# A change to a kernel

A Trainium2 kernel in Tile. Each change is traced through the code before it is run; then its result is given, and at the end why.

## The inputs

From the reference program:

~~~python
D_MODEL = 1024
BATCH = 1
SEQ = 512
DEPTH = 1
HEAD_DIM = 64
MIX_WIDTH = D_MODEL
A_HEADS = (MIX_WIDTH // 2) // HEAD_DIM
A_KV_HEADS = 2
A_GROUP = A_HEADS // A_KV_HEADS
B_HEADS = (MIX_WIDTH // 2) // HEAD_DIM
WINDOW = 128
BLOCK = 128
D_FF = 4 * D_MODEL
EPS = 1e-6
A_Q_W = A_HEADS * HEAD_DIM
A_KV_W = A_KV_HEADS * HEAD_DIM
B_W = B_HEADS * HEAD_DIM
IN_SPLITS = tuple(np.cumsum([A_Q_W, A_KV_W, A_KV_W, B_W, B_W, B_W]).tolist())
IN_WIDTH = A_Q_W + 2 * A_KV_W + 3 * B_W + B_HEADS
GRID_W = 64
CTX_LEN = 256
MIX_WIDTH_2 = D_MODEL
POOL_WIDTH = MIX_WIDTH_2 // 2
N_POOL_GROUPS = 4
POOL_GROUP_DIM = POOL_WIDTH // N_POOL_GROUPS
POOL_WINDOWS = (2, 4, 8, 16)
ATTN_WIDTH = MIX_WIDTH_2 - POOL_WIDTH
N_HEADS = 8
HEAD_DIM_2 = ATTN_WIDTH // N_HEADS
NA_KH = 8
NA_KW = 16
NA_QB = 16
NA_KB = 32
NA_NCB = GRID_W // NA_QB
D_FF_2 = 4 * D_MODEL
N_MOD = 6
_drawn_inputs = setup_inputs
def setup_inputs(seed=0):
    out = dict(first_inputs(seed))
    for name, value in second_inputs(seed + 1).items():
        if name != "x":
            out[name + "_2"] = value
    return out
def setup_inputs(seed=0):
    import zlib
    import numpy as np
    out = dict(_drawn_inputs(seed))
    spreads = {}
    factors = {'attn_norm_g': 4.817,
     'q_norm_a': 8.0,
     'k_norm_a': 8.0,
     'q_norm_b': 8.0,
     'k_norm_b': 8.0,
     'mlp_norm_g': 3.333,
     'ctx_2': 3.126,
     'b_mod_2': 3.074,
     'g_pre_mix_2': 16.209,
     'g_post_mix_2': 26.472,
     'g_post_mlp_2': 25.096,
     'pool_scale_2': 23.256,
     'rpb_2': 200.0,
     'sink_logits': 60.426,
     'c_ctx_2': 3.772,
     'g_pre_mlp_2': 7.008}
    for name, (base, spread) in spreads.items():
        noise = np.random.default_rng([zlib.crc32(name.encode()), seed]).standard_normal(out[name].shape)
        drawn = base * np.exp(spread * noise) if base else spread * noise
        out[name] = __import__('jax').numpy.asarray(drawn.astype(out[name].dtype))
    for name, factor in factors.items():
        out[name] = (out[name] * factor).astype(out[name].dtype)
    return out
~~~

## The kernel

This version passes the check below. Parts that the changes do not touch are left out, as marked.

~~~python
import numpy as np
from contextlib import ExitStack, nullcontext
import concourse.bass as bass
import concourse.tile as tile
from concourse import mybir
from concourse.masks import make_identity
F32 = mybir.dt.float32
F32R = mybir.dt.float32r
AF = mybir.ActivationFunctionType
ALU = mybir.AluOpType
AX = mybir.AxisListType
PSUM = bass.MemoryType.PSUM
DRAM = bass.MemoryType.DRAM
P = 128
SEQ = 512
D = 1024
NT = SEQ // P
KC = D // P
FF = 4 * D
NJ = FF // P
# ... lines 21 to 28 left out
C_TRI = 384
# ... lines 30 to 34 left out
def shape_constants():
# ... lines 36 to 44 left out
    c[:, C_TRI:C_TRI + 896] = tri
    r = np.arange(P)
    used = r < 32
    m = r % 4
    for j, (a, val) in enumerate(((2, 1.0), (3, 1.0), (0, 1.0), (0, -1.0), (1, -1.0), (2, 1.0))):
        if j == 2:
            c[:, C_COEF + j] = used & ((m == 0) | (m == 1))
        elif j == 5:
            c[:, C_COEF + j] = used & ((m == 2) | (m == 3))
        else:
            c[:, C_COEF + j] = np.where(used & (m == a), val, 0.0)
    for g, w in enumerate(WINDOWS):
        lo = w // 2
        hi = w - 1 - lo
        t = np.arange(SEQ)
        cnt = np.clip(t + hi + 1, 0, SEQ) - np.clip(t - lo, 0, SEQ)
        ratio = (np.float32(w) / cnt.astype(np.float32)).astype(np.float32)
        c[:, C_EDGE + 16 * g:C_EDGE + 16 * g + 8] = ratio[:8]
        c[:, C_EDGE + 16 * g + 8:C_EDGE + 16 * g + 16] = ratio[-8:]
    for h in range(8):
        c[:, C_PSEL + h] = r // 4 == h
    for ty, n in enumerate((0, 1, 3)):
        i = np.arange(P) % 16
        qcol = 16 * n + i
        st = np.clip(qcol - 8, 0, 48)[:, None]
        kc = KC0[n] + np.arange(32)[None, :]
        ok = (kc >= st) & (kc < st + 16)
        c[:, C_NAM + 32 * ty:C_NAM + 32 * ty + 32] = np.where(ok, 0.0, -BIG)
    return c
RAWS = 2
KB = 3
C1 = 0
KPG = (1, 3)
NSP = 5
MORE = (0, 1)
EARLY = (2, 1)
A1 = (0, 1, 2)
XR = (3, 5, 7)
A2 = (0, 1, 5, 2, 6)
S2 = (5, 6, 7)
RB2 = 2
RBX = (1, 1)
KPS2 = (2, 0, 1, 3)
LOP = 0
OT = True
DT = False
QKB = 9
PARTS = 5
LA = 2
CA = 0.8
CB = 0.8
RA = (1.2, 1.5)
# ... lines 97 to 103 stand in the diff
SQUARES = ("m1", "m2")
TURN = "vavp"
TURNA = "vvvp"
TURNB = "vvva"
def interleave(main, filler, ratio):
    owed = 0.0
    for c in main:
        owed += ratio * c
        while owed > 0:
            f = next(filler, None)
            if f is None:
                break
            owed -= f
    for _ in filler:
        pass
class Build:
    def __init__(self, tc, a, out):
        self.tc, self.nc, self.a, self.out = tc, tc.nc, a, out
        self.last_turn = None
    def ps(self, tag, name):
        banks = self.rings[tag]
        banks.append(banks.pop(0))
        return self.psum.tile([P, 512], F32, tag=f"bank{banks[-1]}", name=name)
    def banks(self, **rings):
        self.rings = {tag: list(banks) for tag, banks in rings.items()}
    def split(self, hi, lo, src, eng=None):
        self.nc.scalar.activation(out=hi, in_=src, func=AF.Copy)
        self.last_split = (eng or self.nc.vector).tensor_tensor(out=lo, in0=src, in1=hi.bitcast(F32), op=ALU.subtract)
    def mm3(self, out, lh, ll, rh, rl, start, stop):
        mm = self.nc.tensor.matmul
        mm(out=out, lhsT=lh, rhs=rh, start=start, stop=False)
        mm(out=out, lhsT=lh, rhs=rl, start=False, stop=False)
        self.last_mm = mm(out=out, lhsT=ll, rhs=rh, start=False, stop=stop)
    def raw(self, name):
        return self.wp.tile([P, 1024], F32, tag="raw", name=name, bufs=RAWS)
    def part(self, which, name, dt=F32R, shape=(P, 1024)):
        return self.wp.tile(list(shape), dt, tag=which, name=name, bufs=PARTS)
    def weights(self, name, srcs, a, b, gain=None, eng=None):
        return self.parts(name, self.fetch(name, srcs, a, b), a, b, gain, eng)
    def fetch(self, name, srcs, a, b, rv=None):
        rv = (self.raw(name) if rv is None else rv)[:, 0:a * b].rearrange("p (a b) -> p a b", a=a)
        for o, src in srcs:
            self.nc.sync.dma_start(out=rv[:, :, o:o + src.shape[2]], in_=src)
        return rv
    def parts(self, name, rv, a, b, gain=None, eng=None, own=None):
        vh = (own[0] if own else self.part("wh", name + "h"))[:, 0:a * b].rearrange("p (a b) -> p a b", a=a)
        vl = (own[1] if own else self.part("wl", name + "l"))[:, 0:a * b].rearrange("p (a b) -> p a b", a=a)
        if gain is None:
            self.split(vh, vl, rv, eng)
# ... lines 153 to 168 left out
    def kview(self, w, k0, nk, c0, nc_):
        return w[k0 * P:(k0 + nk) * P, c0:c0 + nc_].rearrange("(k p) e -> p k e", p=P)
    def rstd(self, ss, n, width, name, r=None):
# ... lines 172 to 174 left out
        nc.gpsimd.tensor_scalar(out=ss, in0=ss, scalar1=1.0 / width, scalar2=EPS, op0=ALU.mult, op1=ALU.add)
# ... lines 176 to 189 left out
    def mod_T(self, x, cols_, quads, t, name, r=None, tiles=None):
        nc = self.nc
        xr, vtag = tiles or (self.ep.tile([P, D], F32, tag="xr", name=name + "x", bufs=2), "v")
# ... lines 193 to 197 left out
        for qd in range(2):
            pt = self.turned(xr, qd, name)
            v = self.ep.tile([P, 4, P], F32, tag=vtag, name=f"{name}v{qd}", bufs=2 if vtag == "v" else MRAW)
            for j in range(4):
# ... lines 202 to 205 left out
                else:
                    nc.vector.tensor_scalar(out=v[:, j], in0=pt[:, j], scalar1=gain, scalar2=shift, op0=ALU.mult, op1=ALU.add)
# ... lines 208 to 219 left out
    def run(self):
        tc, nc, a = self.tc, self.nc, self.a
        with ExitStack() as es:
            self.psum = es.enter_context(tc.tile_pool(name="psum", bufs=1, space=PSUM))
# ... lines 224 to 228 left out
            self.wp = es.enter_context(tc.tile_pool(name="wp", bufs=1))
# ... lines 230 to 239 left out
            with ExitStack() as ph:
                self.banks(x=(0, 1), o=(2,), t=(3, 4, 7), s=(5, 6))
                self.attention_one(ph)
            with ExitStack() as both:
                self.xc = both.enter_context(tc.tile_pool(name="xc", bufs=1, reuse_waits="tile"))
                with ExitStack() as ph:
                    self.banks(a=A1, t=(3, 4))
                    self.xp = ph.enter_context(tc.tile_pool(name="xp", bufs=1, reuse_waits="tile"))
                    self.ep = ph.enter_context(tc.tile_pool(name="ep", bufs=2, reuse_waits="tile"))
                    hxT = self.dense_one()
                with ExitStack() as ph:
                    self.banks(x=(0, 1), o=(2,), t=(3, 4), s=(5, 6, 7))
                    self.attention_two(ph, hxT)
            with ExitStack() as ph:
                self.banks(a=A2, t=(3, 4))
                self.xp = ph.enter_context(tc.tile_pool(name="xp2", bufs=1, reuse_waits="tile"))
                self.dense_two()
    def attention_one(self, ph):
        tc, nc, a = self.tc, self.nc, self.a
        tp = ph.enter_context(tc.tile_pool(name="t1", bufs=2, reuse_waits="tile"))
        cst = a["consts"]
# ... lines 261 to 265 left out
        def prob(which, name, shape, dt=F32R):
            return tp.tile(shape, dt, tag="pt" + which, name=name, bufs=3)
# ... lines 268 to 274 left out
        def part_of(c, kp, rv=None):
# ... lines 276 to 279 left out
            return self.fetch(f"w{c}_{kp}", srcs, 2, o, rv), (2, o, g[:, 2 * kp:2 * kp + 2])
        def load(c):
            tiles = []
            for kp in range(4):
                rv, (n, w, gain) = part_of(c, kp)
                tiles.append(self.parts(f"w{c}_{kp}", rv, n, w, gain, nc.gpsimd if c > C1 and kp in KPG else None))
# ... lines 286 to 288 left out
        xin = [prob("hl"[t % 2], f"xin{t}", [P, D], F32) for t in range(NT)]
# ... lines 290 to 294 left out
        for kp in range(4):
            first.append(part_of(0, kp, None if kp < 2 else prob("hl"[kp % 2], f"w0r{kp}", [P, D], F32)))
# ... lines 297 to 301 left out
        r1 = const("r1", [P, NT])
# ... lines 303 to 313 left out
        nc.sync.dma_start(out=misc[:, 24:38], in_=cst[:, C_COEF:C_COEF + 14])
        for nm in ("q_norm_a", "q_norm_b"):
            nc.gpsimd.tensor_scalar(out=gn[nm], in0=gn[nm], scalar1=0.125, scalar2=0.0, op0=ALU.mult, op1=ALU.add)
        alibi0 = const("alibi0", [P, 256])
        nc.sync.dma_start(out=alibi0, in_=cst[:, C_ALIBI:C_ALIBI + 256])
# ... lines 319 to 321 left out
        nc.sync.dma_start(out=ctmp, in_=cst[:, C_CAUS:C_CAUS + P])
        nc.vector.tensor_copy(out=causal, in_=ctmp)
        nc.vector.tensor_copy(out=identr, in_=self.ident)
        zf = const("zf", [P, NT, 8])
        def project(c, finish):
            n = sum(w for _, w in segs[c])
# ... lines 328 to 331 left out
            def part(t, kp):
                if kp == 0:
                    accs[t] = self.ps("x", f"pj{c}_{t}")
# ... lines 335 to 342 left out
            def close(t):
                s = tp.tile([P, 392], F32, tag="pj", name=f"pjs{c}_{t}", bufs=2)
# ... lines 345 to 348 left out
            turns = range(NT)
# ... lines 350 to 372 left out
            for t in turns:
# ... lines 374 to 376 left out
                if t == NT - 2 and c + 1 < len(segs):
                    yield from load(c + 1)
        def head_norm(s, nh, name):
# ... lines 380 to 383 left out
            nc.vector.tensor_reduce(out=ss[:, 0:nh], in_=sq[:, 0:w].rearrange("p (h d) -> p h d", h=nh), axis=AX.X, op=ALU.add)
# ... lines 385 to 402 left out
                nc.vector.tensor_copy(out=dl[other, cols], in_=dl[me, cols].bitcast(F32))
        def v_tiles(name):
            return [tp.tile([P, NT, P], F32R, tag="v", name=f"{name}{x}", bufs=8) for x in "hl"]
        class Pairs:
            def __init__(me, names):
                me.names, me.banks, me.n = names, {}, 0
            def put(me, t, srcs):
                for i, src in enumerate(srcs):
                    bank = i // 2
                    if t % 2 == 0 and i % 2 == 0:
                        me.banks[bank] = self.ps("t", f"{me.names}{t}_{bank}")
                    o = (i % 2) * 256 + (t % 2) * P
                    nc.tensor.transpose(out=me.banks[bank][0:src.shape[1], o:o + P], in_=src, identity=self.ident)
            def get(me, i):
                return me.banks[i // 2][:, (i % 2) * 256:(i % 2) * 256 + 256]
        qa = self.quad("qa").rearrange("p a b c -> p (a b) c")
        qa = [qa[:, h, :] for h in range(8)]
        ka = [(qk_tile(f"kah{g_}"), qk_tile(f"kal{g_}")) for g_ in range(2)]
        va = [v_tiles(f"va{g_}") for g_ in range(2)]
        def project_a(i):
            pa = Pairs(f"ta{i}")
            def finish(t, s):
                if i == 0:
                    nc.vector.tensor_tensor(out=zf[:, t, :], in0=s[:, 384:392], in1=bfor, op=ALU.add)
                qn = head_norm(s, 5, f"a{i}{t}")
                self.split(va[i][0][:, t, 0:64], va[i][1][:, t, 0:64], s[:, 320:384])
                pa.put(t, [qn[:, 0:P], qn[:, P:2 * P], qn[:, 2 * P:2 * P + 64]])
                if t % 2 == 1:
                    cols = slice((t - 1) * P, (t + 1) * P)
                    for h in range(4):
                        put_q(qa[4 * i + h], pa.get(h // 2), gn["q_norm_a"], h % 2, cols)
                    put_k(*ka[i], pa.get(2), gn["k_norm_a"], 0, cols, True)
            yield from project(i, finish)
        def project_b(i, out):
            q, k = [[qk_tile(f"{x}b{i}{y}") for y in "hl"] for x in "qk"]
            v = v_tiles(f"vb{i}")
            pb = Pairs(f"tb{i}")
            def finish(t, s):
                qn = head_norm(s, 4, f"b{i}{t}")
                self.split(v[0][:, t, :], v[1][:, t, :], s[:, 256:384])
                pb.put(t, [qn[:, j * P:(j + 1) * P] for j in range(2)])
                if t % 2 == 1:
                    cols = slice((t - 1) * P, (t + 1) * P)
                    for x, (dst, gain) in enumerate(((q, gn["q_norm_b"]), (k, gn["k_norm_b"]))):
                        src = pb.get(x)
                        ac(out=dst[0][:, cols], in_=src, func=AF.Copy, scale=gain)
                        stt(out=dst[1][:, cols], in0=src, scalar=gain, in1=dst[0][:, cols].bitcast(F32), op0=ALU.mult, op1=ALU.subtract)
            yield from project(2 + i, finish)
            out[i] = (q, k, v)
# ... lines 452 to 461 stand in the diff
            ac(out=az, in_=az, func=AF.Ln, bias=1.0)
            stt(out=zf, in0=zf, scalar=0.0, in1=az, op0=ALU.min, op1=ALU.subtract)
            lfx = prob("l", "lfx", [P, NT, P], F32)
            lfh = prob("h", "lfh", [P, 2, NT, P])
            nc.gpsimd.memset(lfx, 0.0)
            for t in range(NT):
# ... lines 468 to 473 stand in the diff
                    mm(out=cps, lhsT=lfh[:, part, t, :], rhs=trir[:, 384 - 128 * t:896 - 128 * t],
                       start=(t == 0 and part == 0), stop=(t == NT - 1 and part == 1))
            chl = prob("l", "chl", [P, 2, SEQ])
            self.split(chl[:, 0], chl[:, 1], cps)
            for dst, o in ((bq, 0), (bk, 3)):
                tmp = tp.tile([P, SEQ], F32, tag="p", name=f"btmp{o}", bufs=3)
                nc.vector.tensor_scalar(out=tmp, in0=chl[:, 0].bitcast(F32), scalar1=coef[:, o:o + 1],
                                        scalar2=coef[:, o + 2:o + 3], op0=ALU.mult, op1=ALU.add)
                stt(out=dst, in0=chl[:, 1].bitcast(F32), scalar=coef[:, o + 1:o + 2], in1=tmp, op0=ALU.mult, op1=ALU.add)
        mixT = self.mixT = []
        def weighted(o, rows, terms):
            seq = []
            for c, vh, vl, rh, rl in terms:
                seq += [(c, vh, rh), (c, vh, rl), (c, vl, rh)]
            seq.append(seq.pop(2))
            for i, (c, l, r) in enumerate(seq):
                mm(out=o[0:64, c], lhsT=l[:, rows], rhs=r, start=(i == 0), stop=(i == len(seq) - 1))
        def mixed(o, quad, pair, u):
            cols = slice(u * 256, u * 256 + 256)
            for h in range(2):
                rows = slice(64 * h, 64 * h + 64)
                self.split(quad[rows, pair, 0, cols], quad[rows, pair, 1, cols], o[0:64, h * 256:h * 256 + 256])
        def attn_a(pairs):
            prs, pths, os_ = {}, {}, {}
            def scores(pair, n):
                kh, kl = ka[pair // 2]
                c0 = 128 if n == 0 else 0
                ks = slice(max(n - 1, 0) * P, (n + 1) * P)
                qs = slice(n * P, (n + 1) * P)
                s = self.ps("s", f"sa{pair}_{n}").rearrange("p (h k) -> p h k", h=2)
                m = self.small("m", f"ma{pair}_{n}")
                den = self.small("den", f"da{pair}_{n}")
                es_ = self.small("es", f"ea{pair}_{n}")
                pr = prs[pair, n] = tp.tile([P, 2, 256], F32, tag="p", name=f"p{pair}_{n}", bufs=3)
                for h in range(2):
                    hh = 2 * pair + h
                    mm(out=s[:, h, c0:256], lhsT=qa[hh][:, qs], rhs=kh[:, ks], start=True, stop=False)
                    mm(out=s[:, h, c0:256], lhsT=qa[hh][:, qs], rhs=kl[:, ks], start=False, stop=True)
                for h in range(2):
                    hh = 2 * pair + h
                    nc.vector.tensor_tensor_reduce(
                        out=s[:, h, c0:256], in0=s[:, h, c0:256], in1=tab[:, hh, c0:256], scale=1.0,
                        scalar=sink[:, hh:hh + 1], op0=ALU.add, op1=ALU.max, accum_out=m[:, h:h + 1])
                nc.vector.tensor_scalar(out=m[:, 2:4], in0=m[:, 0:2], scalar1=-1.0, scalar2=None, op0=ALU.mult)
                for h in range(2):
                    ac(out=pr[:, h, c0:256], in_=s[:, h, c0:256], func=AF.Exp, bias=m[:, 2 + h:3 + h], accum_out=den[:, h:h + 1])
                nc.vector.tensor_tensor(out=es_[:, 0:2], in0=sink[:, 2 * pair:2 * pair + 2], in1=m[:, 0:2], op=ALU.subtract)
                ac(out=es_[:, 0:2], in_=es_[:, 0:2], func=AF.Exp)
                nc.vector.tensor_tensor(out=den[:, 0:2], in0=den[:, 0:2], in1=es_[:, 0:2], op=ALU.add)
# ... lines 523 to 525 left out
            def turn(pair, n):
                u = n // 2
                if n % 2 == 0:
                    pths[pair, u] = prob("h", f"pah{pair}{u}", [P, 2, 4, P]), prob("l", f"pal{pair}{u}", [P, 2, 4, P])
                ph_, pl_ = pths[pair, u]
                pr = prs.pop((pair, n))
                tps = self.ps("t", f"ta{pair}_{n}").rearrange("p (h b q) -> p h b q", h=2, b=2)
# ... lines 533 to 550 left out
            units = [(pair, n) for pair in pairs for n in range(NT)]
# ... lines 552 to 564 left out
        def attn_b(pair, q, k, v):
# ... lines 566 to 573 left out
            def scores(u, h, tt):
# ... lines 575 to 577 left out
                s = self.ps("s", f"sb{pair}_{t}{h}")
# ... lines 579 to 582 left out
                m = self.small("m", f"mb{pair}_{t}{h}")
                den = self.small("den", f"db{pair}_{t}{h}")
                nc.vector.tensor_reduce(out=m[:, 0:1], in_=s[:, 0:n], axis=AX.X, op=ALU.max, negate=True)
                pr = prs[u, h, tt] = tp.tile([P, SEQ], F32, tag="p", name=f"pb{pair}_{t}{h}", bufs=3)
# ... lines 587 to 589 left out
            def turn(u, h, tt):
                t = 2 * u + tt
                n = (t + 1) * P
                if tt == 0:
                    if u == 1:
                        pths[u, h] = [prob(x, f"pb{x}{pair}{u}{h}", [P, 4, 256]) for x in "hl"]
                    elif h == 0:
                        both = [prob(x, f"pb{x}{pair}{u}", [P, 2, 2, 256]) for x in "hl"]
# ... lines 598 to 601 left out
                tps = self.ps("t", f"tb{pair}_{t}{h}")
# ... lines 603 to 622 left out
            for x in range(len(units) + LA + 1):
# ... lines 624 to 630 left out
                y -= 1
                if y >= 0 and y % 2 == 1:
                    u, h, _ = units[y]
                    values(u, h)
                    yield CB * 0.8
        for _ in project_a(0):
            pass
        tab = self.gp.tile([P, 8, 256], F32, tag="g", name="alibi")
        for h in range(8):
            ac(out=tab[:, h, :], in_=alibi0, func=AF.Copy, scale=-(2.0 ** -(h + 1)))
        mixT.append(self.quad("mixT0"))
        b = {}
        gates()
        interleave(attn_a((0, 1)), project_a(1), RA[0])
        interleave(attn_a((2, 3)), project_b(0, b), RA[1])
        mixT.append(self.quad("mixT1"))
        for i in range(4):
            interleave(attn_b(i, *b.pop(i)), project_b(i + 1, b) if i < 3 else iter(()), RB)
    def out_proj(self, w, mixT, evac, name):
        for half in range(2):
            self.token_major(f"{name}{half}", KC, lambda kp: self.weights(f"{name}w{half}{kp}", [(0, self.kview(w, 2 * kp, 2, half * 512, 512))], 2, 512),
                             lambda k: mixT[k // 4][:, k % 4], lambda t, acc: evac(half, t, acc), OT)
    def out_proj_rows(self, w, mixT, evac, name, kps):
        tiles = []
        both = self.ep.tile([P, 4, 2, SEQ], F32R, tag="xquad", name=name + "wx", bufs=1)
        for half in range(2):
            for kp in kps:
                n = f"{name}w{half}{kp}"
                srcs = [(0, self.kview(w, 2 * kp, 2, half * 512, 512))]
                i = len(tiles) - PARTS
                if i < 0:
                    own = None
                elif i < 2:
                    own = [both[:, 2 * i + x].rearrange("p a b -> p (a b)") for x in range(2)]
                else:
                    own = [self.ep.tile([P, 1024], F32R, tag=f"w{x}{i}", name=f"{n}{x}", bufs=1) for x in "hl"]
                rv = self.ep.tile([P, 1024], F32, tag="wraw", name=n + "r", bufs=2) if len(tiles) in XR else None
                tiles.append(self.parts(n, self.fetch(n, srcs, 2, 512, rv), 2, 512, own=own))
        turns = {}
        for t in range(NT):
            cols = slice(t * P, (t + 1) * P)
            for half in range(2):
                acc = self.ps("a", f"{name}{half}_{t}")
                for x, kp in enumerate(kps):
                    behind = turns.get(t - RB2) if (half, x) == RBX else None
                    with self.tc.issue_after(behind.ins) if behind else nullcontext():
                        wh, wl = tiles[half * 4 + x]
                        for i in range(2):
                            m = mixT[kp // 2][:, 2 * (kp % 2) + i]
# ... lines 680 to 686 stand in the diff
                accs[t] = self.ps("a", f"{name}_{t}")
            cols = slice(t * P, (t + 1) * P)
            for i in range(2):
                k = 2 * kp + i
                m = moving(k)
                self.mm3(accs[t], m[:, 0, cols], m[:, 1, cols], wh[:, i, :], wl[:, i, :], k == 0, k == nk - 1)
            if k == nk - 1:
                evac(t, accs[t])
        if in_turn:
            tiles = [weights(kp) for kp in range(nk // 2)]
            turns = {}
            for t in range(nt):
                for kp in range(nk // 2):
                    behind = turns.get(t - 2) if kp == KB else None
                    with self.tc.issue_after(behind.ins) if behind else nullcontext():
                        part(t, kp, *tiles[kp])
                turns[t], self.last_turn = self.last_turn, None
        else:
            for kp in range(nk // 2):
# ... lines 706 to 711 stand in the diff
        hq = {}
        def up(j):
            wh, wl = self.weights(f"{name}u{j}", [(0, self.kview(w1, 0, KC, j * P, P))], KC, P)
            acc = self.ps("s", f"{name}up{j}")
            nsp = 2 if j < NSP else 1
            w = SEQ // nsp
            if j % 4 == 0:
                hq[j // 4] = self.hquad(f"{name}hid{j // 4}")
            qd = hq[j // 4]
            for sp in range(nsp):
                cols = slice(sp * w, (sp + 1) * w)
                for k in range(KC):
                    hqd = hT[k // 4]
                    self.mm3(acc[:, cols], wh[:, k, :], wl[:, k, :], hqd[:, k % 4, 0, cols], hqd[:, k % 4, 1, cols], k == 0, k == KC - 1)
            r = self.ep.tile([P, SEQ], F32, tag="relu", name=f"{name}re{j}", bufs=2)
            s = self.ep.tile([P, SEQ], F32, tag="sqr", name=f"{name}sq{j}", bufs=2)
            ac(out=r, in_=acc, func=AF.Relu)
            nc.vector.scalar_tensor_tensor(out=s, in0=acc, scalar=0.0, in1=r, op0=ALU.max, op1=ALU.mult)
            self.split(qd[:, j % 4, 0, :], qd[:, j % 4, 1, :], s)
        s_banks = self.rings["s"]
        self.rings["s"] = s_banks + list(MORE)
        for g in range(NJ // G):
            for j in range(g * G, (g + 1) * G):
                if j == NSP:
                    self.rings["s"] = s_banks
# ... lines 737 to 748 stand in the diff
            return self.quad(name)
        return self.ep.tile([P, 4, 2, SEQ], F32R, tag="xquad", name=name, bufs=1)
    def mods(self):
        nc, a = self.nc, self.a
        ac = nc.scalar.activation
        ep = self.ep
        sc = ep.tile([P, 2, KC], F32, tag="silu", name="silu_c", bufs=1)
        se = ep.tile([P, 2, KC], F32, tag="silue", name="silu_e", bufs=1)
        nc.gpsimd.dma_start(out=sc[:, 0, :], in_=a["c_2"][0].rearrange("(k p) -> p k", p=P))
        nc.gpsimd.dma_start(out=sc[:, 1, :], in_=a["c_ctx_2"].rearrange("(k p) -> p k", p=P))
        ac(out=se, in_=sc, func=AF.Exp, scale=-1.0)
        nc.vector.tensor_scalar(out=se, in0=se, scalar1=1.0, scalar2=None, op0=ALU.add)
        nc.vector.reciprocal(out=se, in_=se)
        nc.vector.tensor_tensor(out=sc, in0=sc, in1=se, op=ALU.mult)
        ones = ep.tile([P, P], F32R, tag="ones", name="ones", bufs=1)
        nc.vector.tensor_scalar(out=ones, in0=self.ident, scalar1=0.0, scalar2=1.0, op0=ALU.mult, op1=ALU.add)
        todo = {0: [(0, None, 1), (1, None, 7)], 1: [(0, "g_pre_mix_2", 0), (1, "g_pre_mix_2", 6)], 2: [(0, "g_post_mix_2", 2)],
                3: [(0, None, 4)], 4: [(0, "g_pre_mlp_2", 3)], 5: [(0, "g_post_mlp_2", 5)]}
        yield
        for cb in range(6):
            accs = [ep.tile([P, D], F32, tag=f"macc{s}", name=f"macc{cb}{s}", bufs=1) for s, _, _ in todo[cb]]
            for k in range(KC):
                rw = ep.tile([P, D], F32, tag="mraw", name=f"mod{cb}{k}", bufs=2)
                nc.sync.dma_start(out=rw, in_=a["w_mod_2"][0, k * P:(k + 1) * P, cb * D:(cb + 1) * D])
                for s in range(len(accs)):
                    if k == 0:
                        with self.tc.issue_after(self.turned_in.ins) if cb == 0 else nullcontext():
                            nc.vector.tensor_scalar(out=accs[s], in0=rw, scalar1=sc[:, s, k:k + 1], scalar2=None, op0=ALU.mult)
                    else:
                        nc.vector.scalar_tensor_tensor(out=accs[s], in0=rw, scalar=sc[:, s, k:k + 1], in1=accs[s],
                                                       op0=ALU.mult, op1=ALU.add)
                yield
            for _ in range(MLAG):
                yield
            behind = self.last_mm
            for (s, gname, dst) in todo[cb]:
                ah = self.part("wh", f"mh{cb}{s}")
                al = self.part("wl", f"ml{cb}{s}")
                self.split(ah, al, accs[s])
                row = ep.tile([P, D], F32, tag="xr", name=f"mrow{cb}{s}", bufs=2)[0:1, :]
                nc.gpsimd.dma_start(out=row, in_=a["b_mod_2"][:, cb * D:(cb + 1) * D])
                for hf in range(2):
                    pt = self.ps("t", f"mp{cb}{s}{hf}")
                    cols = slice(hf * 512, hf * 512 + 512)
                    with self.tc.issue_after(behind.ins):
                        nc.tensor.matmul(out=pt, lhsT=ones, rhs=ah[:, cols], start=True, stop=False)
                    nc.tensor.matmul(out=pt, lhsT=ones, rhs=al[:, cols], start=False, stop=True)
                    nc.vector.tensor_tensor(out=row[:, cols], in0=pt[0:1, :], in1=row[:, cols], op=ALU.add)
                if gname:
                    gr = ep.tile([P, D], F32, tag="xr", name=f"grow{cb}{s}", bufs=2)[0:1, :]
                    nc.gpsimd.dma_start(out=gr, in_=a[gname])
                    nc.vector.scalar_tensor_tensor(out=row, in0=row, scalar=(1.0 if cb in (1, 4) else 0.0),
                                                   in1=gr, op0=ALU.add, op1=ALU.mult)
                nc.gpsimd.dma_start(out=self.modrows[dst:dst + 1, :], in_=row)
                yield
    def row(self, dst, r):
        self.nc.gpsimd.dma_start(out=dst, in_=self.modrows[r, :].partition_broadcast(P))
    def dense_one(self):
        nc, a = self.nc, self.a
        ac = nc.scalar.activation
        x = [self.xp.tile([P, D], F32, tag=f"x{t}", name=f"xa{t}") for t in range(NT)]
        for t in range(NT):
            nc.gpsimd.dma_start(out=x[t], in_=a["x"][0, t * P:(t + 1) * P, :])
        g = self.gp.tile([P, 2, D], F32, tag="g", name="g_mlp")
        nc.gpsimd.dma_start(out=g[:, 0, :], in_=a["mlp_norm_g"].partition_broadcast(P))
        hT = [self.quad(f"hT{i}") for i in range(2)]
        r2 = self.xc.tile([P, NT], F32, name="r2")
        def evac1(half, t, acc):
            cols = slice(half * 512, half * 512 + 512)
            nc.vector.tensor_tensor(out=x[t][:, cols], in0=acc, in1=x[t][:, cols], op=ALU.add)
            xg = self.ep.tile([P, D], F32, tag="xr", name=f"xg{half}{t}", bufs=2)
            (nc.vector if half else nc.gpsimd).tensor_tensor(out=xg[:, cols], in0=x[t][:, cols], in1=g[:, 0, cols], op=ALU.mult)
            self.split_T(xg, hT, t, f"n2_{t}", (half,))
            if half == 1:
                self.inv_rms(x[t], r2, t, f"r2_{t}", self.ep.tile([P, D], F32, tag="xr", name=f"xs{t}", bufs=2))
# ... lines 824 to 841 stand in the diff
                for t in range(2):
# ... lines 843 to 850 stand in the diff
            cols = slice(half * 512, half * 512 + 512)
            nc.vector.scalar_tensor_tensor(out=x[t][:, cols], in0=acc, scalar=r2[:, t:t + 1], in1=x[t][:, cols],
                                           op0=ALU.mult, op1=ALU.add)
            if grp == NJ // 8 - 1 and half == 1:
                if t == 0:
                    gx.append(self.columns("g_mod1", (0, 1)))
                    hxT.extend(self.quad(f"hxT{i}") for i in range(2))
                nc.gpsimd.dma_start(out=self.xspill[t * P:(t + 1) * P, :], in_=x[t])
                self.mod_T(x[t], gx[0], hxT, t, f"n3_{t}")
        self.mlp(hT, a["w_up"], a["w_down"], evac2, extra, "m1")
        w_in = a["w_in_2"][0]
        hc = hcq[0]
        for i in range(4):
            wh, wl = self.weights(f"wkc{i}", [(0, self.kview(w_in, 0, KC, 1024 + i * P, P))], KC, P)
            acc = self.ps("s", f"kc{i}")
            for k in range(KC):
                self.mm3(acc[:, 0:256], wh[:, k, :], wl[:, k, :], hc[:, k, 0, :], hc[:, k, 1, :], k == 0, k == KC - 1)
            self.split(self.kc[:, i, 0], self.kc[:, i, 1], acc[:, 0:256])
        self.early = {(kind, 0): self.weights_two(kind, 0) for kind in EARLY}
        self.token_major("vc", KC, lambda kp: self.weights(f"wvc{kp}", [(0, self.kview(w_in, 2 * kp, 2, 1536, 512))], 2, 512),
                         lambda k: hc[:, k], lambda t, acc: self.split(self.vc[:, t, 0], self.vc[:, t, 1], acc), False, 2)
        return hxT
    def weights_two(self, kind, i):
        return self.weights(f"w2{kind}_{i}", [(0, self.kview(self.a["w_in_2"][0], 0, KC, kind * 512 + i * P, P))], KC, P)
    def attention_two(self, ph, hxT):
        tc, nc, a = self.tc, self.nc, self.a
        tp = ph.enter_context(tc.tile_pool(name="t2", bufs=2, reuse_waits="tile"))
        cst = a["consts"]
        ac = nc.scalar.activation
        mm = nc.tensor.matmul
        w_in = a["w_in_2"][0]
        def const(name, shape, dt=F32):
            return tp.tile(shape, dt, name=name, tag=name, bufs=1)
        def prob(which, name, shape):
            return tp.tile(shape, F32R, tag="pt" + which, name=name, bufs=3)
        mixT = [self.quad(f"mixU{i}") for i in range(2)]
        self.mixT = mixT
        rp = const("rp", [P, 64])
        nc.gpsimd.memset(rp, 0.0)
        nc.gpsimd.dma_start(out=rp[0:120, 16:47], in_=a["rpb_2"][0].rearrange("h r c -> (h r) c"))
        nc.gpsimd.dma_start(out=self.rpbpad, in_=rp)
        nam = const("nam", [P, 3, 32])
        nc.gpsimd.dma_start(out=nam, in_=cst[:, C_NAM:C_NAM + 96].rearrange("p (y c) -> p y c", y=3))
        misc = const("misc2", [P, 68])
        psc = misc[:, 0:4]
        edge = misc[:, 4:68]
        nc.gpsimd.dma_start(out=psc, in_=a["pool_scale_2"][0].rearrange("(g p) -> p g", p=P))
        nc.gpsimd.dma_start(out=edge, in_=cst[:, C_EDGE:C_EDGE + 64])
        def project(kind, i, accs):
            wh, wl = self.early.pop((kind, i), None) or self.weights_two(kind, i)
            acc = self.ps("x", f"x2{kind}_{i}")
# ... lines 902 to 911 left out
        def prep(i, out):
# ... lines 913 to 918 left out
            G = self.raw(f"G{i}").rearrange("p (h r c) -> p h r c", h=2, r=8)
            rpt = self.rpbpad
            for h in range(2):
                src = bass.AP(tensor=rpt.tensor, offset=rpt.offset + (2 * i + h) * 960, ap=[[64, 8], [1, 16], [1, 512]])
                nc.gpsimd.dma_start(out=G[:, h].rearrange("p r c -> p (r c)"), in_=src)
# ... lines 924 to 927 left out
            for h in range(2):
                for y in range(3):
                    o = -KOFF[y]
                    nc.gpsimd.tensor_tensor(out=tb[:, h, y], in0=G[:, h, ::-1, o:o + 32][:, :, ::-1],
                                            in1=nam[:, y, :].unsqueeze(1).to_broadcast([P, 8, 32]), op=ALU.add)
# ... lines 933 to 953 left out
        def attn(i, qT, kT, kcT, v, tb):
            vh, vl, ch, cl = v
            pths, ptls, prs = {}, {}, {}
            def scores(u, h, nn):
# ... lines 958 to 966 left out
                nc.vector.tensor_tensor_reduce(
                    out=s[:, 0:256], in0=s[:, 0:256], in1=tb[:, h, KTYPE[n]].rearrange("p r c -> p (r c)"), scale=1.0,
                    scalar=-BIG, op0=ALU.add, op1=ALU.max, accum_out=m[:, 0:1])
# ... lines 970 to 975 left out
            def turn(u, h, nn):
                n = 2 * u + nn
                if nn == 0:
                    pths[u, h], ptls[u, h] = prob("h", f"nph{i}{u}{h}", [P, 4, 2, P]), prob("l", f"npl{i}{u}{h}", [P, 4, 2, P])
# ... lines 980 to 1014 left out
            for x in range(len(units) + LA + 1):
# ... lines 1016 to 1023 left out
                if 0 <= y and y % 2 == 1:
                    u, h, _ = units[y]
# ... lines 1026 to 1029 left out
        def pool(g):
# ... lines 1031 to 1043 left out
            for st in range(g + 1):
# ... lines 1045 to 1048 left out
                nc.gpsimd.tensor_tensor(out=nxt[:, l:h], in0=cur[:, l - a0:h - a0], in1=cur[:, l - a1:h - a1], op=ALU.add)
# ... lines 1050 to 1069 left out
        for _ in prep(0, r):
            pass
# ... lines 1072 to 1074 left out
    def mlp_seven(self, hT, w1, w2, hidx, Y, rbufs, extra, sizes, name, sums=None):
# ... lines 1076 to 1079 left out
        ep = self.ep
# ... lines 1081 to 1089 left out
        def up(j, i, seven):
            wh, wl = self.weights(f"{name}u{j}", [(0, self.kview(w1, 0, KC, j * P, P))], KC, P)
# ... lines 1092 to 1119 left out
            tt(out=s1, in0=a21, in1=a22, op=ALU.add)
# ... lines 1121 to 1135 left out
        def times(g, n, o, b, evac, in_turn=False):
# ... lines 1137 to 1139 left out
            for q, tau in ([(q, tau) for tau in range(2) for q in range(nq)] if in_turn else [(q, tau) for q in range(nq) for tau in range(2)]):
# ... lines 1141 to 1145 left out
                if in_turn and q == nq - 1:
                    evac(tau, accs[tau])
            if not in_turn:
                for tau in range(2):
                    evac(tau, accs[tau])
        def down(g):
            def into(*ns):
                def evac(tau, acc):
                    for n, first in ns:
                        if g == 0 and first:
                            ac(out=Y[n][tau], in_=acc, func=AF.Copy)
                        else:
                            tt(out=Y[n][tau], in0=acc, in1=Y[n][tau], op=ALU.add)
                    extra()
                return evac
# ... lines 1161 to 1177 left out
        def joined():
            for out, p, q, op in ((7, 6, 7, ALU.add), (4, 7, 4, ALU.subtract), (3, 3, 5, ALU.add), (3, 6, 3, ALU.add), (5, 7, 5, ALU.add)):
                for tau in range(2):
                    tt(out=Y[out][tau], in0=Y[p][tau], in1=Y[q][tau], op=op)
        def last_plain(evac):
            for half in range(2):
                def evac_(t, acc):
                    evac(half, t, acc)
                j = first[-1]
                self.token_major(f"{name}d{half}", sizes[-1],
                                 lambda q: self.weights(f"{name}d{half}{q}", [(0, self.kview(w2, j + 2 * q, 2, half * 512, 512))], 2, 512),
                                 plain, evac_, half == 1)
        def last_seven(done, fetch_x):
# ... lines 1191 to 1194 left out
            def evac1(tau, acc):
                ac(out=p1[tau], in_=acc, func=AF.Copy)
                pt(out=Y[2][tau], in0=Y[2][tau], in1=p1[tau], op=ALU.add)
            def evac5(tau, acc):
                ac(out=p5[tau], in_=acc, func=AF.Copy)
                for n in (3, 5):
                    pt(out=Y[n][tau], in0=Y[n][tau], in1=p5[tau], op=ALU.add)
            def evac6(tau, acc):
                tt(out=u[tau], in0=acc, in1=p1[tau], op=ALU.add)
                pt(out=Y[3][tau], in0=Y[3][tau], in1=u[tau], op=ALU.add)
            def evac7(tau, acc):
                tt(out=c[tau], in0=acc, in1=u[tau], op=ALU.add)
                tt(out=Y[5][tau], in0=Y[5][tau], in1=c[tau], op=ALU.add)
                done(2 + tau, 1, True, Y[5][tau])
                pt(out=Y[4][tau], in0=Y[4][tau], in1=c[tau], op=ALU.add)
            def evac4(tau, acc):
                tt(out=Y[4][tau], in0=Y[4][tau], in1=acc, op=ALU.subtract)
                done(2 + tau, 0, False, Y[4][tau])
            def evac3(tau, acc):
                tt(out=Y[3][tau], in0=acc, in1=Y[3][tau], op=ALU.add)
                done(tau, 1, True, Y[3][tau])
            def evac2(tau, acc):
                tt(out=Y[2][tau], in0=acc, in1=Y[2][tau], op=ALU.add)
                done(tau, 0, False, Y[2][tau])
# ... lines 1219 to 1239 left out
        for g in range(len(sizes) - 1):
            for i in range(sizes[g]):
# ... lines 1242 to 1245 left out
                extra()
            down(g)
        def last_ups(seven, hook):
            joined()
            for i in range(sizes[-1]):
                up(first[-1] + i, i, seven)
                hook(i)
        return last_ups, last_plain, last_seven
    def squares(self, src, ss, second, name, tag="sqr", eng=None):
# ... lines 1255 to 1258 left out
        if not second:
            eng.tensor_scalar(out=ss[:, 0:1], in0=ss[:, 0:1], scalar1=1.0 / D, scalar2=EPS, op0=ALU.mult, op1=ALU.add)
            return None
        eng.tensor_scalar(out=ss[:, 1:2], in0=ss[:, 1:2], scalar1=1.0 / D, scalar2=ss[:, 0:1], op0=ALU.mult, op1=ALU.add)
        nc.gpsimd.tensor_tensor(out=ss[:, 2:3], in0=ss[:, 1:2], in1=self.nhalf[:, 0:1], op=ALU.pow)
        return ss[:, 2:3]
    def post(self, x, ys, r):
        for half in range(2):
            cols = slice(half * 512, half * 512 + 512)
            self.nc.vector.scalar_tensor_tensor(out=x[:, cols], in0=ys[half], scalar=r, in1=x[:, cols], op0=ALU.mult, op1=ALU.add)
            yield half, cols
    def dense_two(self):
        tc, nc, a = self.tc, self.nc, self.a
        y = [self.xp.tile([P, D], F32, tag=f"y{t}", name=f"y{t}") for t in range(NT)]
# ... lines 1273 to 1276 left out
        ssq = [self.small("ss", f"ssy{t}") for t in range(NT)]
        with ExitStack() as ph:
            self.ep = ph.enter_context(tc.tile_pool(name="ep2", bufs=2, reuse_waits="tile"))
            x = [self.ep.tile([P, D], F32, tag=f"x{t}", name=f"xb{t}", bufs=1) for t in range(NT)]
# ... lines 1281 to 1293 left out
        self.banks(a=(0, 1, 2, 3, 4), s=S2)
        with ExitStack() as ph:
            self.ep = ph.enter_context(tc.tile_pool(name="ep3", bufs=2, reuse_waits="tile"))
            hidx = self.ep.tile([P, 7168], F32R, tag="hidx", name="m2hidx", bufs=1)
            more = self.ep.tile([P, D], F32, tag="more", name="m2more", bufs=1)
            Y = {n: [b[:, h * 512:h * 512 + 512] for h in range(2)]
                 for n, b in ((2, y[0]), (3, y[1]), (4, y[2]), (5, y[3]), (6, more), (7, gg[:, 0, :]))}
# ... lines 1301 to 1304 left out
            ss2 = [self.small("ss", f"ss2{t}") for t in range(NT)]
# ... lines 1306 to 1309 left out
            def done(t, half, first, z):
# ... lines 1311 to 1319 left out
            fetch_x(range(NT))
            def evac(half, t, acc):
                z = Y[((2, 3), (4, 5))[t // 2][half]][t % 2]
                nc.vector.tensor_tensor(out=z, in0=acc, in1=z, op=ALU.add)
                done(t, half, half == 0, z)
            last_plain(evac)
# ... lines 1326 to 1345 left out
~~~

## The check

Each version is built for the chip and then run in the instruction-level simulator with its race detector on. The run must end, and the outputs must be finite and agree with the reference within bounds. A version can fail by a data race, a semaphore race, a deadlock, NaN or inf, wrong values, a read of memory that it has not written, or a refusal by the build. The simulator fills memory that was never written with NaN and refuses most reads of bytes that still belong to an earlier tile. Tile gives a tile its slot at its first write; tiles of one tag take their slots in the order in which the code first writes them, while other ready work may be reordered; a deadlock over slots is found when the kernel is built. The race detector takes semaphore waits and drains, with what follows from them, as order. Queue order serves between TensorE's matmuls and transposes, except in the row-tile case below; on another engine it does not order a compute instruction's write after an earlier compute instruction's read, whatever the distance. It also counts as data races, when nothing orders them, two engines on one PSUM bank and 32-partition quadrant, reads included; two matmuls from different row tiles of one tiling mode into one bank and quadrant; and two Pool instructions in which different Q7 cores both read or both write the same 16 partitions, the cores being counted from each operand's start partition. A wait on an engine's compute instruction covers its earlier compute instructions. Most reads of SBUF or PSUM bytes last written under another tensor's name are refused, padding included.

## Change 1, to the kernel above

~~~diff
--- before.py
+++ after.py
@@ -97,7 +97,7 @@
 RB = 1.5
 PBUF = 3
 RATIO = 1.6
-MLAG = 4
+MLAG = 3
 MRAW = 4
 RB_2 = 6
 SIZES_2 = (8, 8, 8, 4, 4)
@@ -452,10 +452,6 @@
         bq = const("bq", [P, SEQ], F32R)
         bk = const("bk", [P, SEQ], F32R)
         def gates():
-            traw = prob("l", "traw", [P, 896], F32)
-            nc.sync.dma_start(out=traw, in_=cst[:, C_TRI:C_TRI + 896])
-            trir = prob("h", "trir", [P, 896])
-            nc.vector.tensor_copy(out=trir, in_=traw)
             az = const("az", [P, NT, 8])
             stt(out=az, in0=zf, scalar=-1.0, in1=zf, op0=ALU.mult, op1=ALU.max)
             ac(out=az, in_=az, func=AF.Exp, scale=-1.0)
@@ -468,6 +464,10 @@
                 nc.vector.tensor_copy(out=lfx[:, t, 0:32].rearrange("p (h r) -> p h r", r=4),
                                       in_=zf[:, t, :].unsqueeze(2).to_broadcast([P, 8, 4]))
             self.split(lfh[:, 0], lfh[:, 1], lfx)
+            traw = prob("l", "traw", [P, 896], F32)
+            nc.sync.dma_start(out=traw, in_=cst[:, C_TRI:C_TRI + 896])
+            trir = prob("h", "trir", [P, 896])
+            nc.vector.tensor_copy(out=trir, in_=traw)
             cps = self.ps("s", "cps")
             for t in range(NT):
                 for part in range(2):
@@ -680,7 +680,7 @@
                             self.mm3(acc, m[:, 0, cols], m[:, 1, cols], wh[:, i, :], wl[:, i, :], x == 0 and i == 0, x == 3 and i == 1)
                 evac(half, t, acc)
             turns[t], self.last_turn = self.last_turn, None
-    def token_major(self, name, nk, weights, moving, evac, in_turn, nt=NT):
+    def token_major(self, name, nk, weights, moving, evac, in_turn, nt=NT, hook=lambda: None):
         accs = {}
         def part(t, kp, wh, wl):
             if t not in accs:
@@ -706,6 +706,7 @@
                 wh, wl = weights(kp)
                 for t in range(nt):
                     part(t, kp, wh, wl)
+                hook()
     def mlp(self, hT, w1, w2, evac, extra, name, G=8):
         nc = self.nc
         ac = nc.scalar.activation
@@ -737,12 +738,10 @@
                 up(j)
                 extra(g)
             for half in range(2):
-                def evac_(t, acc):
-                    extra(g)
-                    evac(g, half, t, acc)
                 self.token_major(f"{name}d{g}{half}", G,
                                  lambda q: self.weights(f"{name}d{g}{half}{q}", [(0, self.kview(w2, g * G + 2 * q, 2, half * 512, 512))], 2, 512),
-                                 lambda i: hq[(g * G + i) // 4][:, i % 4], evac_, DT or (g == NJ // G - 1 and half == 1))
+                                 lambda i: hq[(g * G + i) // 4][:, i % 4], lambda t, acc: evac(g, half, t, acc),
+                                 DT or (g == NJ // G - 1 and half == 1), hook=lambda: extra(g))
     def hquad(self, name):
         self.nhq = getattr(self, "nhq", -1) + 1
         if self.nhq % 3 < 2:
@@ -824,18 +823,17 @@
                 nc.gpsimd.tensor_tensor(out=r2[:, t:t + 1], in0=r2[:, t:t + 1], in1=r2[:, t:t + 1], op=ALU.mult)
         self.out_proj(a["w_out"], self.mixT, evac1, "o1")
         self.turned_in = self.last_split
-        self.banks(a=(0, 1, 2), t=(3, 4), s=(5, 6, 7))
+        self.banks(a=(0, 1, 2, 5), t=(3, 4), s=(6, 7))
         self.kc = self.xc.tile([P, 4, 2, 256], F32R, name="kc")
         self.vc = self.xc.tile([P, 2, 2, 512], F32R, name="vc")
         gen = self.mods()
         hcq = []
-        seen = set()
+        calls = [0]
         def extra(grp):
-            next(gen, None)
-            if grp == 3 and 3 not in seen:
-                seen.add(3)
-                for _ in gen:
-                    pass
+            calls[0] += 1
+            for _ in range(1 + calls[0] % 2):
+                more = next(gen, "done") != "done"
+            if grp == 3 and not more and not hcq:
                 hcq.append(self.ep.tile([P, 8, 2, 256], F32R, tag="xquad", name="hcT", bufs=1))
                 hcT = [hcq[0][:, 0:4], hcq[0][:, 4:8]]
                 gc = self.columns("g_ctx", (6, 7))
@@ -843,8 +841,6 @@
                     cx = self.raw(f"ctx{t}")
                     nc.sync.dma_start(out=cx, in_=a["ctx_2"][0, t * P:(t + 1) * P, :])
                     self.mod_T(cx, gc, hcT, t, f"nc_{t}")
-            else:
-                next(gen, None)
         hxT = []
         gx = []
         def evac2(grp, half, t, acc):
~~~

### Trace

1. Hunks in order.
 - `MLAG` goes from 4 to 3, which changes the number of yields in `mods`.
 - In `gates`, `traw`/`trir` (tags ptl/pth, 3 slots each) move behind `lfx`/`lfh`.
 - `token_major` gains `hook`, called after each `kp` of the branch that is not in turn.
 - `mlp` drops `evac_` and passes `hook=lambda: extra(g)`.
 - The rings in `dense_one` become a=(0,1,2,5) and s=(6,7).
 - `extra` advances `gen` by 2 or 1 steps per call and builds `hcT` once `gen` is exhausted in group 3. The `else` step is removed.

2. Gates, slots. The old ptl order was traw, lfx, chl and the new one is lfx, traw, chl. The old pth order was trir, lfh and the new one is lfh, trir. Could `chl` need a slot still held? Three slots carry three tiles, and the last reader of `lfx` (`self.split(lfh[:, 0], lfh[:, 1], lfx)`) and of `traw` (the copy to `trir`) both come earlier in code. The largest shape in either tag is still 1024 words. No wait points forward.

3. Gates, data. The matmul reads `trir[:, 384 - 128 * t:896 - 128 * t]`: columns 384 to 896 at t=0 and 0 to 512 at t=3, all within the 896 that `tensor_copy(out=trir, in_=traw)` writes. `traw` is filled by its own DMA over all 896 columns. `lfx` is cleared by `memset` and then partly overwritten, and `lfh` gets both halves from the split. Every byte has a writer under its own name before the first matmul, and Tile tracks the edges DMA to copy to matmul. This closes.

4. Closures. Does `lambda t, acc: evac(g, half, t, acc)` see wrong values? `token_major` runs within the same trip of both loops, so g and half are current. `hook=lambda: extra(g)` likewise. The other callers, `out_proj` (`OT` as `in_turn`) and "vc" (`False, 2`), pass positionally and `hook` sits after `nt`, so nothing shifts. The default hook does nothing.

5. Is `gen` exhausted in time, so that `hc = hcq[0]` exists? Yields of `mods`: 1 at the start; per cb, 8 in the k loop and 3 for MLAG; per entry of `todo`, one each: 2+2+1+1+1+1 = 8. The total is 1 + 6*11 + 8 = 75, so the 76th `next` returns "done".
 Calls of `extra`: each group has 8 from the ups. Each half has 4 hooks where `in_turn` is false. Groups 0 to 2 give 16 each, 48 calls in all. Odd calls step twice and even ones once, so 48 calls make 72 steps.
 Group 3: call 49 (j=24) brings 74, call 50 (j=25) brings 75, call 51 (j=26) performs steps 76 and 77, and both return "done". `more` is False, `grp == 3` holds and `hcq` is empty, so `hcT` is built at j=26.
 Later calls find `hcq` non-empty. A plain yield gives None, which differs from "done", so no false end. The missing hooks in group 3, half 1 (in turn) do not matter.

6. Rows read through `self.columns("g_ctx", (6, 7))`: row 7 is written by cb 0 and row 6 by cb 1, both traced well before call 51. `g_mod1` reads rows 0 and 1 in the last token-major pass. All six cb are traced by then, so `modrows` holds every row needed. The body of `columns` is left out, but these two calls keep their relative order.

7. The xquad tag has one slot. `hquad` returns it when the counter mod 3 is 2: hid2 and hid5. Hid5 covers j=20 to 23, read last by the group 2 down passes. `hcT` now first appears at j=26, with hid6 (j 24 to 27) and hid7 from `quad`. All readers of hid5 precede it in code, so the slot comes free. `hcT`'s readers (kc and vc) end before `ep` closes.

8. Ring a. Old state: four accumulators over three banks, accs[3] waiting for bank 0 while the matmuls of t=0 for kp 1 to 3 went ahead through Tile's reordering, with four weight parts kept in `PARTS = 5` slots. That resolves the old count. With the hook placed between kps, `mods` can put `mh`/`ml` into the same wh/wl tags between the weights of one pass: would six parts have to be live? With a=(0,1,2,5) the four accumulators have four different banks, so the matmuls of kp 0 for all t precede the next part and wait only on earlier evacuations. The part of kp 0 is released without anything later in code. `mh` and `ml` are released by the two `mp` matmuls inside one generator step. No slot wait points forward.

9. `issue_after(behind.ins)`, with `behind = self.last_mm`. Could this close a cycle, now that it may name the mm of kp at t=3 inside a pass? `behind` is an earlier instruction, whose operands are an earlier weight part and a bank freed by earlier work. The later weights wait on `mh`'s slot, which waits on `mp`, which waits on `behind`. The chain only goes back. Fewer lag yields only make `behind` an earlier instruction relative to later work.

10. Ring s. `s_banks` is [6,7]; with `MORE` it is [6,7,0,1] for j=0 to 4, then [6,7]. Each `up` keeps one accumulator, read by Relu and the vector op before the next reuse. Banks 0 and 1 are taken by ring a in the group 0 down pass, again through tags bank0 and bank1, so Tile orders the change of owner. The kc accumulators alternate 6 and 7; "vc" needs two of ring a.

11. PSUM conflicts. In `dense_one` bank 5 previously served ups and kc; now it serves ring a's accumulators, always under tag bank5. The `mp` and transpose tiles use 3 and 4. No two live tiles share a bank, so interleaving the `mp` matmuls into an open pass does not touch its written-bits; the Trainium skill (PSUM page) confines the clearing by a first matmul to its own bank and quadrants. For nsp=2 the second half's start clears bits of the first half's columns, whose group has already ended, and the data stay.

12. The in-turn pass of group 3, half 1: `tiles` keeps four parts of five, with no hook inside. `turns.get(t - 2)` at kp=3 refers to transposes from `mod_T` of t-2, whose accumulator is complete. With four banks nothing waits on a later evacuation.

13. Other tags in `mods`: xr has 2 slots for `row` and `gr`, both dead at the yield. `mraw` is used and dead within one step. `macc` of one cb is read by the split before the next cb writes it. For ctx, `raw` has 2 slots and is called after `up(26)`'s weights were split, so `cx` waits only on finished work. No new tile size appears, so space is unchanged.

14. Weighing. The riskiest access is `mh`/`ml` in the wh/wl ring during an open down pass; the line `self.banks(a=(0, 1, 2, 5), ...)` closes it by giving all four accumulators a bank. Second is `hcq[0]`, closed by the count 76 at call 51 in group 3. The arithmetic on each value is unchanged. The forecast is that the version passes.

Verdict before the run: it passes the check (chance of passing: 90 in 100).

### Result

The version passed the check.

## Why change 1 passed

A near version deadlocked:

~~~text
DeadlockException: Deadlock detected!
Tile mrow10_4211 (needed by I-4212, InstDMACopy from kernel.py::788) is waiting for a slot of tag 'xr' of pool 'ep' (bufs=2); all of that tag's slots are held by mrow00_3887, mrow01_3902.
Tile m1d00_3_3876 (needed by I-3877, InstMatmult from kernel.py::134) is waiting for a slot of tag 'bank0' of pool 'psum' (bufs=1); all of that tag's slots are held by m1d00_0_3855.
Tile m1d003h_3989 (needed by I-3991, InstActivation from kernel.py::130) is waiting for a slot of tag 'wh' of pool 'wp' (bufs=5); all of that tag's slots are held by m1d000h_3851, m1d001h_3915, m1d002h_3951, mh00_3883, mh01_3898.
[cut]
~~~

From that version to this one:

~~~diff
--- before.py
+++ after.py
@@ -824,5 +824,5 @@
         self.out_proj(a["w_out"], self.mixT, evac1, "o1")
         self.turned_in = self.last_split
-        self.banks(a=(0, 1, 2), t=(3, 4), s=(5, 6, 7))
+        self.banks(a=(0, 1, 2, 5), t=(3, 4), s=(6, 7))
         self.kc = self.xc.tile([P, 4, 2, 256], F32R, name="kc")
         self.vc = self.xc.tile([P, 2, 2, 512], F32R, name="vc")
~~~

The riskiest place is the first group 0 down pass. `hook()` now runs after each `kp`, and after each but the last four accumulators are open. Eight ups make 12 generator steps, so the ninth call, after kp 0, runs steps 13 and 14, which create mh00 and mh01. There `behind = self.last_mm` names the kp 0 matmul of t=3.

With three banks, m1d00_3 needs bank0, held by m1d00_0. That accumulator ends only after kp 3, whose part m1d003h needs a `wh` slot. The message lists all five as held: parts 0 to 2, which t=3 must still read, and mh00 and mh01, whose `mp` matmuls stand behind the blocked matmul. The wait of mrow10 in `xr`, whose two slots mrow00 and mrow01 hold, follows from the same block.

`self.banks(a=(0, 1, 2, 5), t=(3, 4), s=(6, 7))`, the only line that differs, gives t=3 its own bank. Its kp 0 matmul then waits only on earlier work, the `mp` matmuls run, and the slots come free. The rule is that a slot wait must not depend on work behind it; it comes from the code and the message. Before the change, `extra` ran inside a down pass only in `evac_`, when `self.last_mm` ended a finished accumulator, so three banks sufficed. The build finds the cycle, so no program reaches a chip.

The trace in hindsight. The forecast was right. Steps 8 and 9 decided it: five part slots against four weight parts plus two `mh` tiles, and `behind` naming the t=3 matmul of an open pass. The near version's message confirms the slots; the tie through `behind` is read from the code. Step 8 is false in one count: "the two mp matmuls"; each entry has four, two per half over two halves, of which two read `mh` and two read `ml`. The conclusion stands. Step 4 is incomplete in its list of the other callers: `last_plain` in `mlp_seven` also calls `token_major`, with `half == 1` as its last positional argument, so nothing shifts there either. Step 5 recounts correctly: 75 yields, 72 steps after 48 calls, `hcT` at call 51. The pass settles the doubts on `hcq[0]`, the `xquad` slot and the moved `traw`/`trir`. Steps 6 and 12 lean partly on left-out bodies (`columns`, `mod_T`).

To carry over. When a callback moves inside a pass that opens several accumulators, check that each has its own PSUM bank, and count the weight slots that the callback's tiles hold while `issue_after` ties them to a matmul of that pass.
